# A change to a kernel

A Trainium2 kernel in Tile. Each change is traced through the code before it is run; then its result is given, and at the end why.

## The inputs

From the reference program:

~~~python
D_MODEL = 1024
BATCH = 1
SEQ = 512
DEPTH = 2
CHUNK = 64
EPS = 1e-6
HEAD_DIM = 64
H_A = D_MODEL // (2 * HEAD_DIM)
A_PREV_CHUNKS = 8
MAX_REL_DIST = 256
H_B = D_MODEL // (2 * HEAD_DIM)
H_B_KV = H_B // 4
B_WINDOW = 128
B_PREV_CHUNKS = B_WINDOW // CHUNK
ATTN_PROJ = 3 * H_A * HEAD_DIM + H_B * HEAD_DIM + 2 * H_B_KV * HEAD_DIM
D_INNER = 2 * D_MODEL
SSM_HEAD_DIM = 64
SSM_HEADS = D_INNER // SSM_HEAD_DIM
SSM_GROUPS = 4
SSM_STATE = 128
SSM_CONV = 4
SSD_CHUNK = 64
SSM_CONV_CH = D_INNER + 2 * SSM_GROUPS * SSM_STATE
SSM_PROJ = D_INNER + SSM_CONV_CH + SSM_HEADS
D_FF = ((8 * D_MODEL // 3 + 127) // 128) * 128
FFN_CONV = 3
N_A_LAYERS = DEPTH // 2
N_B_LAYERS = DEPTH - N_A_LAYERS
CONV_WIDTH = 31
DIFF_HEADS = 8
DIFF_HEAD_DIM = 64
DIFF_V_DIM = 2 * DIFF_HEAD_DIM
ROT_DIM = DIFF_HEAD_DIM // 4
ROPE_THETA = 500000.0
Q_BLOCK = 128
MEM_TOKENS = 256
MEM_HEADS = 4
MEM_HEAD_DIM = D_MODEL // MEM_HEADS
FFN_HIDDEN = -(-(8 * D_MODEL) // (3 * 256)) * 256
def setup_inputs(seed=0):
    out = dict(first_inputs(seed))
    for name, value in second_inputs(seed + 1).items():
        if name != "x":
            out[name + "_2"] = value
    return out
def setup_inputs(seed=0):
    import zlib
    import numpy as np
    out = dict(_drawn_inputs(seed))
    spreads = {}
    factors = {'q_norm_a': 7.153,
     'k_norm_a': 7.672,
     'q_norm_b': 5.0,
     'k_norm_b': 4.255,
     'ffn_conv_b': 3.245,
     'norm_mix_2': 5.823,
     'norm_mem_2': 8.0,
     'norm_ffn_2': 4.509,
     'norm_final_2': 25.63,
     'conv_b_pw1_2': 8.0,
     'conv_b_dw_2': 4.812,
     'conv_ln_g_2': 4.957,
     'conv_ln_b_2': 8.0,
     'conv_b_pw2_2': 5.491,
     'kv_norm_2': 6.828,
     'diff_lambda_q1_2': 3.634,
     'diff_lambda_k1_2': 7.067,
     'diff_lambda_k2_2': 7.846,
     'diff_subln_g_2': 170.124,
     'sinks': 64.0}
    for name, (base, spread) in spreads.items():
        noise = np.random.default_rng([zlib.crc32(name.encode()), seed]).standard_normal(out[name].shape)
        drawn = base * np.exp(spread * noise) if base else spread * noise
        out[name] = __import__('jax').numpy.asarray(drawn.astype(out[name].dtype))
    for name, factor in factors.items():
        out[name] = (out[name] * factor).astype(out[name].dtype)
    return out
~~~

## The kernel

This version passes the check below. Parts that the changes do not touch are left out, as marked.

~~~python
import math
from contextlib import ExitStack
import numpy as np
import concourse.bass as bass
import concourse.tile as tile
from concourse import mybir
F32 = mybir.dt.float32
F32R = mybir.dt.float32r
I32 = mybir.dt.int32
AF = mybir.ActivationFunctionType
ALU = mybir.AluOpType
AX = mybir.AxisListType
PSUM = bass.MemoryType.PSUM
P = 128
T = 512
D = 1024
KD = D // P
FF = 2816
KF = FF // P
MT = 256
# ... lines 21 to 45 left out
class WeightStream:
    def __init__(self, k, plan, ahead):
        self.k, self.plan, self.ahead = k, plan, ahead
        self.loaded = 0
        self.split = 0
        self.used = 0
        self.raw, self.ready = {}, {}
    def _load(self, upto):
        k = self.k
        while self.loaded < min(upto, len(self.plan)):
            key, src, kt, n, sp = self.plan[self.loaded]
            raw = k.wpool.tile([P, 1024], F32, tag="raw", name=f"raw{self.loaded}", bufs=k.RAW)
            k.nc.sync.dma_start(out=raw[:, : kt * n].rearrange("p (k n) -> p k n", n=n), in_=src)
            self.raw[self.loaded] = raw
            self.loaded += 1
    def _split(self, upto):
        k = self.k
        while self.split < min(upto, len(self.plan)):
            i = self.split
            key, src, kt, n, sp = self.plan[i]
            raw = self.raw.pop(i)
            m = kt * n
            if sp:
                hi = k.wpool.tile([P, 1024], F32R, tag="whi", name=f"whi{i}", bufs=k.SPL)
                lo = k.wpool.tile([P, 1024], F32R, tag="wlo", name=f"wlo{i}", bufs=k.SPL)
                k.nc.scalar.copy(out=hi[:, :m], in_=raw[:, :m])
                k.nc.vector.tensor_tensor(out=lo[:, :m], in0=raw[:, :m], in1=hi[:, :m].bitcast(F32), op=ALU.subtract)
                v = lambda t: t[:, :m].rearrange("p (k n) -> p k n", n=n)
                self.ready[i] = (v(hi), v(lo))
            else:
                self.ready[i] = (raw[:, :m].rearrange("p (k n) -> p k n", n=n), None)
            self.split += 1
    def get(self, key, ahead=None):
        i = self.used
        assert self.plan[i][0] == key, (self.plan[i][0], key)
        self.used += 1
        ahead = self.ahead if ahead is None else ahead
        self._load(i + 1 + ahead + 1)
        self._split(i + 1 + ahead)
        return self.ready.pop(i)
class K:
# ... lines 87 to 94 stand in the diff
        self.uid = 0
        tp = lambda **kw: ctx.enter_context(tc.tile_pool(**kw))
        self.cpool = tp(name="const", bufs=1)
        self.wpool = tp(name="weights", bufs=1)
        self.xpool = tp(name="resid", bufs=1)
        self.hpool = tp(name="h", bufs=1)
        self.tpool = tp(name="temps", bufs=2)
        self.ps = tp(name="psum", bufs=2, space=PSUM)
        self.acc_tags = ["acc", "tp", "o"]
        self.acc_i = 0
    def name(self, s):
        self.uid += 1
        return f"{s}_{self.uid}"
    def tmp(self, tag, shape=(P, T), dt=F32, bufs=None, pool=None):
        return (pool or self.tpool).tile(list(shape), dt, tag=tag, name=self.name(tag), bufs=bufs or 2)
    def bank(self, tag):
        return self.ps.tile([P, T], F32, tag=tag, name=self.name(tag), bufs=2)
    def acc(self):
        t = self.acc_tags[self.acc_i % len(self.acc_tags)]
        self.acc_i += 1
        return self.bank(t)
    def prm(self, name, i=0, n=1, rows=P):
        o = _OFF[name] + i
        return self.prm_t[:rows, o : o + n]
    def mm(self, out, lhsT, rhs, start, stop):
        self.nc.tensor.matmul(out=out, lhsT=lhsT, rhs=rhs, start=start, stop=stop)
    def tt(self, out, a, b, op, eng=None):
        (eng or self.nc.vector).tensor_tensor(out=out, in0=a, in1=b, op=op)
    def stt(self, out, a, s, b, op0, op1, eng=None):
        (eng or self.nc.vector).scalar_tensor_tensor(out=out, in0=a, scalar=s, in1=b, op0=op0, op1=op1)
    def ts(self, out, a, s1, op0, s2=None, op1=None, eng=None):
        e = eng or self.nc.vector
        if s2 is None:
            e.tensor_scalar(out=out, in0=a, scalar1=s1, scalar2=None, op0=op0)
        else:
            e.tensor_scalar(out=out, in0=a, scalar1=s1, scalar2=s2, op0=op0, op1=op1)
    def act(self, out, a, func, **kw):
        self.nc.scalar.activation(out=out, in_=a, func=func, **kw)
    def split(self, hi, lo, src):
        self.nc.scalar.copy(out=hi, in_=src)
        self.tt(lo, src, hi.bitcast(F32), ALU.subtract)
    def transpose(self, out, in_):
        n = in_.shape[0]
        self.nc.tensor.transpose(out, in_, self.ident[:n, :n])
    def rsqrt(self, out, v, shape, tag, pool=None):
        nc = self.nc
        s = self.tmp("rs_i" + tag, shape, I32, 1, pool)
        t = self.tmp("rs_t" + tag, shape, F32, 1, pool)
        self.ts(s, v.bitcast(I32), 1, ALU.logical_shift_right)
        self.ts(s, s, -1, ALU.mult, 1597463007, ALU.add)
        y = s.bitcast(F32)
        for it in range(3):
            self.stt(t, y, -0.5, y, ALU.mult, ALU.mult)
            self.tt(t, t, v, ALU.mult)
            self.stt(out, t, 1.5, y, ALU.add, ALU.mult)
            y = out
    def block(self, keys, hi, lo, kts, out, first=True, last=True, n=None):
        kk = 0
        tot = len(kts)
        for key in keys:
            whi, wlo = self.ws.get(key)
            for c in range(whi.shape[1]):
                k = kts[kk]
                self.mm(out, whi[:, c, :], hi[k], first and kk == 0, False)
                self.mm(out, whi[:, c, :], lo[k], False, False)
                self.mm(out, wlo[:, c, :], hi[k], False, last and kk == tot - 1)
                kk += 1
        assert kk == tot
    def proj(self, name, j, hi, lo, pt=None):
        pt = self.acc() if pt is None else pt
        self.block([(name, j)], hi, lo, list(range(len(hi))), pt)
        return pt
    def proj2(self, a, b, hi, lo, tags=None, late=1):
        pts = [self.acc() if tags is None else self.bank(tags[i]) for i in range(2)]
        ws = [self.ws.get(a), self.ws.get(b, self.ws.ahead - 1)]
        n = len(hi)
        for ks in (range(n - late), range(n - late, n)):
            for pt, (whi, wlo) in zip(pts, ws):
                for k in ks:
                    self.mm(pt, whi[:, k, :], hi[k], k == 0, False)
                    self.mm(pt, whi[:, k, :], lo[k], False, False)
                    self.mm(pt, wlo[:, k, :], hi[k], False, k == n - 1)
        return pts
    def proj_tok(self, name, half, hi, lo, evac):
        pts = [self.bank(t) for t in ("acc", "acc", "tp", "tp")]
        for c in range(4):
            whi, wlo = self.ws.get((name, half * 4 + c))
            for kc in range(2):
                k = 2 * c + kc
                for t in range(4):
                    sl = slice(t * P, (t + 1) * P)
                    self.mm(pts[t], hi[k][:, sl], whi[:, kc, :], k == 0, False)
                    self.mm(pts[t], hi[k][:, sl], wlo[:, kc, :], False, False)
                    self.mm(pts[t], lo[k][:, sl], whi[:, kc, :], False, k == KD - 1)
        for t in range(4):
            evac(t, pts[t])
    def stats(self, sq):
        pst = self.bank("sc")
        for j in range(4):
            self.mm(pst[:, j : j + 1], sq[:, j * P : (j + 1) * P], self.ones[:, 0:1], True, True)
        return pst
    def rows(self, col, tag="rbc", bufs=2, pool=None):
        pb = self.bank("sc")
        for j in range(4):
            self.mm(pb[:, j * P : (j + 1) * P], col[:, j : j + 1].to_broadcast([P, P]), self.ident, True, True)
        r = self.tmp(tag, bufs=bufs, pool=pool)
        self.nc.scalar.copy(out=r, in_=pb)
        return r
    def rstd_col(self, sq, n, eps):
        pst = self.stats(sq)
        v = self.tmp("v4", (P, 4))
        self.ts(v, pst[:, :4], 1.0 / n, ALU.mult, eps, ALU.add)
        r = self.tmp("r4", (P, 4))
        self.rsqrt(r, v, (P, 4), "4")
        return r
# ... lines 210 to 268 left out
    def attention(self):
        nc, d, tc = self.nc, self.d, self.tc
        ctx = ExitStack()
        with ctx:
# ... lines 273 to 281 left out
            for i, (nm, j) in enumerate(tiles):
# ... lines 283 to 285 left out
                sq = self.tmp("sqt")
# ... lines 287 to 305 left out
            for h in range(8):
                s = mk("strip", bufs=4)
                strips.append(s)
                def fill(h=h, s=s):
# ... lines 310 to 318 left out
            for i, (nm, j) in enumerate(tiles):
                g = {"kb": self.prm("k_norm_b"), "ka": self.prm("k_norm_a"),
                     "qb": gq[:, 1:2], "qa": gq[:, 0:1]}[nm]
                pb = self.bank("sc")
# ... lines 323 to 337 left out
            def info(u):
                kind, j, qt = u
# ... lines 340 to 342 left out
            def s1(u):
                kind, j, qt = u
# ... lines 345 to 351 left out
                for s in range(2):
                    pb = slice(64 * s, 64 * s + 64)
                    self.mm(psc[s][:, :n], q[pb, qt * P : (qt + 1) * P], kk[pb, k0 : k0 + n], True, True)
                for s in range(2):
# ... lines 356 to 358 left out
                    if kind == "a":
                        bias = strips[2 * j + s][0][:, T - n : T]
                        init = 3.0e38
                    else:
                        bias = bst[:, j + 4 * s, 256 - n : 256]
# ... lines 364 to 379 left out
            def s3(u):
                p = st[u][0]
                _, n = info(u)
                pT = self.tmp("att_pT", (P, 2, T), bufs=2, pool=pool)
# ... lines 384 to 392 left out
            ob = {}
            def s4(u):
                kind, j, qt = u
                pT = st.pop(u)[2]
# ... lines 397 to 400 left out
                for c in range(n // P):
                    kt = k0 // P + c
                    for s in range(2):
                        vv = va[:, kt, (2 * j + s) * 64 : (2 * j + s + 1) * 64] if kind == "a" else vb[:, kt, s * 64 : s * 64 + 64]
                        self.mm(o[64 * s : 64 * s + 64, qt * P : (qt + 1) * P], vv, pT[:, s, c * P : (c + 1) * P],
                                c == 0, c == n // P - 1)
                if qt == 3:
                    k = j if kind == "a" else 4 + j
                    tags = (f"qk{9 + j}", f"qk{5 + j}") if kind == "a" else (f"qk{1 + j}", f"olo{j}")
                    self.ohi[k], self.olo[k] = mk(tags[0], dt=F32R), mk(tags[1], dt=F32R)
                    self.split(self.ohi[k], self.olo[k], o)
            self.pipeline(units, [(s1, 0), (s2, 1), (s3, 2), (s4, 3)])
            self.norm_out("attn_out", self.ohi, self.olo, ("norm_ffn", 0))
# ... lines 414 to 425 left out
    def ffn(self, tag, layer, gain, conv):
        nc, tc = self.nc, self.tc
        with tc.tile_pool(name="ffn" + tag, bufs=1, reuse_waits="tile") as pool:
            mk = lambda tag, shape=(P, T), dt=F32, bufs=1: self.tmp(tag, shape, dt, bufs, pool)
# ... lines 430 to 432 left out
            for j in range(KF):
# ... lines 434 to 437 left out
                if conv:
# ... lines 439 to 443 left out
                    self.act(c, g[:, 2:], AF.Identity, scale=w(2), bias=self.prm("ffn_conv_b", layer * KF + j))
                    self.stt(c, g[:, 1 : T + 1], w(1), c, ALU.mult, ALU.add)
                    self.stt(c, g[:, 0:T], w(0), c, ALU.mult, ALU.add)
# ... lines 447 to 450 left out
                if pu is None:
# ... lines 452 to 454 left out
                self.tt(u, u, c, ALU.mult)
                self.split(ahi[j], alo[j], u)
# ... lines 457 to 461 left out
    def merge(self, a, b):
        n, m, j = len(a), len(b), 0
        for i, f in enumerate(a):
            f()
            while j < m and (j + 1) * n <= (i + 1) * m:
                b[j]()
                j += 1
        while j < m:
            b[j]()
            j += 1
    def ssm_dt(self, mk):
        nc = self.nc
        R = (32, T)
        pt = self.acc()
        whi, wlo = self.ws.get(("ssm_dt", 0))
        for k in range(KD):
            self.mm(pt[:32], whi[:, k, :], self.hhi[k], k == 0, False)
            self.mm(pt[:32], whi[:, k, :], self.hlo[k], False, False)
            self.mm(pt[:32], wlo[:, k, :], self.hhi[k], False, k == KD - 1)
        v, e, q, s, r = (mk(n, R) for n in ("y0", "y1", "y2", "y3", "gsq"))
        self.evac(v, pt[:32])
        self.ts(v, v, self.prm("ssm_dt_bias", rows=32), ALU.add)
        self.stt(e, v, -1.0, v, ALU.mult, ALU.min)
        self.act(e, e, AF.Exp)
        self.ts(q, e, 2.0, ALU.add)
        nc.vector.reciprocal(out=r, in_=q)
        self.tt(q, e, r, ALU.mult)
        self.tt(r, q, q, ALU.mult)
        self.ts(s, r, 1.0 / 13, ALU.mult)
        for c in (11, 9, 7, 5, 3):
            self.stt(s, s, 1.0 / c, r, ALU.add, ALU.mult)
        self.stt(s, s, 1.0, q, ALU.add, ALU.mult)
        self.ts(v, v, 0.0, ALU.max)
        dt = e
        self.stt(dt, s, 2.0, v, ALU.mult, ALU.add)
        na = mk("na", (32, 1))
        self.act(na, self.prm("ssm_a_log", rows=32), AF.Exp)
        self.ts(v, dt, na, ALU.mult, -1.0, ALU.mult)
        acs = mk("dt_acs", R)
        for c in range(4):
            sl = slice(c * P, (c + 1) * P)
            nc.vector.tensor_tensor_scan(out=acs[:, sl], data0=self.ones[:32, :], data1=v[:, sl], initial=0.0,
                                         op0=ALU.mult, op1=ALU.add)
        w = q
        for c in range(4):
            sl = slice(c * P, (c + 1) * P)
            self.ts(w[:, sl], acs[:, sl], acs[:, (c + 1) * P - 1 : (c + 1) * P], ALU.subtract)
        self.act(w, w, AF.Exp, scale=-1.0)
        self.tt(w, w, dt, ALU.mult)
        el = mk("dt_el", (32, 4))
        self.act(el, acs.rearrange("p (c l) -> p c l", l=P)[:, :, P - 1], AF.Exp)
        eld = mk("dt_eld", (32, 4, 32))
        self.tt(eld, self.ident[:32, :32].unsqueeze(1).to_broadcast([32, 4, 32]),
                el.unsqueeze(2).to_broadcast([32, 4, 32]), ALU.mult)
        self.acs_hi, self.acs_lo = mk("acs_hi", R, F32R), mk("acs_lo", R, F32R)
        self.split(self.acs_hi, self.acs_lo, acs)
        def tail():
            pt = self.bank("tp")
            for i, t in enumerate((acs, dt, w)):
                for c in range(4):
                    o = (i * 4 + c) * 32
# ... lines 523 to 530 stand in the diff
        with tc.tile_pool(name="ssm", bufs=1, reuse_waits="tile") as pool:
            mk = lambda tag, shape=(P, T), dt=F32, bufs=1: self.tmp(tag, shape, dt, bufs, pool)
            hi, lo = self.hhi, self.hlo
            xs, bt, ct = {}, {}, {}
            def conv_tile(i, store, key, tag, pt=None):
                def f(pt=pt):
                    pt = self.proj("ssm_xbc", i, hi, lo) if pt is None else pt
                    g = mk("cpad", (P, T + 3), bufs=2)
                    nc.vector.memset(g[:, 0:3], 0.0)
                    self.evac(g[:, 3:], pt)
                    w = lambda t: self.prm("ssm_conv_w", t * 24 + i)
                    c = mk(tag, bufs=2)
                    self.act(c, g[:, 3:], AF.Identity, scale=w(3), bias=self.prm("ssm_conv_b", i))
                    for t in (2, 1, 0):
                        self.stt(c, g[:, t : t + T], w(t), c, ALU.mult, ALU.add)
# ... lines 546 to 560 left out
            def out_chunk(g, c):
                def f():
                    whi, wlo = self.ws.get(("ssm_out", 4 * g + c))
                    yh, yl = yn[g]
                    for b in range(2):
                        pt = self.acc()
                        for k in range(4):
                            self.mm(pt, whi[:, 4 * b + k, :], yh[k], k == 0, False)
                            self.mm(pt, whi[:, 4 * b + k, :], yl[k], False, False)
                            self.mm(pt, wlo[:, 4 * b + k, :], yh[k], False, k == 3)
                        n = 2 * c + b
                        if g < 3:
                            self.tt(self.x[n], self.x[n], pt, ALU.add)
# ... lines 574 to 576 left out
            def ssd(g):
# ... lines 578 to 580 left out
                def u0():
                    pt = self.bank("tp")
# ... lines 583 to 585 left out
                    nc.scalar.copy(out=btok, in_=pt)
                    pc = self.bank("tp")
                    for c in range(4):
                        sl = slice(c * P, (c + 1) * P)
                        self.mm(pc[:, sl], B[:, sl], C[:, sl], True, True)
                    cb = mk("cbm")
                    self.tt(cb.rearrange("p (c l) -> p c l", l=P), pc.rearrange("p (c l) -> p c l", l=P),
                            self.tri.unsqueeze(1).to_broadcast([P, 4, P]), ALU.mult)
                    st["btok"], st["cb"] = btok, cb
                def chunk(c):
                    def f():
                        pt = self.bank("tp")
                        for j in range(4):
                            self.transpose(pt[:, j * P : (j + 1) * P], xs[(g, j)][:, c * P : (c + 1) * P])
                        v3 = lambda t: t.rearrange("p (h e) -> p h e", e=64)
                        bc = lambda t: t[:, c, 8 * g : 8 * g + 8].unsqueeze(2).to_broadcast([P, 8, 64])
                        xd = mk(f"xd{c}")
                        self.tt(v3(xd), v3(pt), bc(self.dt_tok), ALU.mult)
                        st["xd", c] = xd
                        if c < 3:
                            xw = mk("xw", bufs=2)
                            self.tt(v3(xw), v3(pt), bc(self.w_tok), ALU.mult)
                            st["xw", c] = xw
                    return f
                def state(c):
                    def f():
                        pt = self.bank("tp")
                        self.mm(pt, st["btok"][:, c * P : (c + 1) * P], st["xw", c], True, True)
                        s = mk(f"s{c}")
                        if c == 0:
                            nc.scalar.copy(out=s, in_=pt)
                        else:
                            v3 = lambda t: t.rearrange("p (h e) -> p h e", e=64)
                            self.tt(v3(s), v3(st["s", c - 1]),
                                    self.el_bc[:, c, 8 * g : 8 * g + 8].unsqueeze(2).to_broadcast([P, 8, 64]), ALU.mult)
                            self.tt(s, s, pt, ALU.add)
                        st["s", c] = s
                    return f
                u.append(u0)
                for c in range(4):
                    u.append(chunk(c))
                    if 1 <= c < 4:
                        u.append(state(c - 1))
                def head_a(e):
                    def f():
                        h = 8 * g + e
                        pb = self.bank("sc")
                        sel = self.identr[:32, h : h + 1].to_broadcast([32, P])
# ... lines 634 to 646 stand in the diff
                def pair_b(j):
                    def f():
                        py = self.bank("o")
                        hs = [(e, slice(64 * (e % 2), 64 * (e % 2) + 64), slice(64 * e, 64 * e + 64)) for e in (2 * j, 2 * j + 1)]
                        for c in range(4):
                            sl = slice(c * P, (c + 1) * P)
                            for e, rows, ec in hs:
                                self.mm(py[rows, sl], st["xd", c][:, ec], st["m", e][:, sl], True, c == 0)
                            if c > 0:
                                for e, rows, ec in hs:
                                    self.mm(py[rows, sl], st["s", c - 1][:, ec], st["ce", e][:, (c - 1) * P : c * P], False, True)
                        y = mk(f"y{j}")
                        self.stt(y, xs[(g, j)], self.prm("ssm_d", 4 * g + j), py, ALU.mult, ALU.add)
                        self.tt(y, y, zs[(g, j)], ALU.mult)
                        yt[(g, j)] = y
                        if j == 0:
                            st["sq"] = mk("gsq")
                            self.act(st["sq"], y, AF.Square)
                        else:
                            s = self.tmp("sqt")
                            self.act(s, y, AF.Square)
                            self.tt(st["sq"], st["sq"], s, ALU.add)
# ... lines 669 to 677 left out
                def norm():
                    rb = self.rows(self.rstd_col(st["sq"], 512, 1e-6), tag="rbg", bufs=1, pool=pool)
                    yh = [mk(f"yh{j}", dt=F32R) for j in range(4)]
                    yl = [mk(f"yl{j}", dt=F32R) for j in range(4)]
                    for j in range(4):
                        y = yt[(g, j)]
                        self.stt(y, y, self.prm("ssm_norm", 4 * g + j), rb, ALU.mult, ALU.mult)
                        self.split(yh[j], yl[j], y)
# ... lines 686 to 688 left out
            pb, pc = self.proj2(("ssm_xbc", 16), ("ssm_xbc", 20), hi, lo)
            tail = self.ssm_dt(mk)
            first = group_proj(0)
            first[0](pb)
# ... lines 693 to 696 left out
            for g in range(4):
                fill = [z_tile(g, j) for j in range(4)]
                if g < 3:
                    fill += group_proj(g + 1)
                if g > 0:
                    fill += [out_chunk(g - 1, c) for c in range(4)]
                late = fill[-self.LATE :] if g == 3 else []
                fill[0]()
                self.merge(ssd(g), fill[1 : len(fill) - len(late)])
# ... lines 706 to 710 left out
    def mem_kv(self, layer, pool, spill=False):
        nc, d = self.nc, self.d
        if not spill:
            self.mT = self.tmp("memT", (P, KD, MT), F32, 1, pool)
            nc.sync.dma_start(out=self.mT, in_=d["memT"].rearrange("k p m -> p k m"))
        else:
            dram = self.ctx.enter_context(self.tc.tile_pool(name="dram", bufs=1, space=bass.MemoryType.DRAM))
            self.kv_dram = [dram.tile([P, KD, MT], F32, name="k1"), dram.tile([P, 2, D], F32, name="v1")]
        mT = self.mT
        if spill:
            kT = v = None
        else:
# ... lines 723 to 741 stand in the diff
            def part(c):
                def f():
                    w, _ = self.ws.get((f"mem_v{layer}", 4 * h + c))
                    if c == 0:
                        st["p"] = [self.acc(), self.acc()]
                    for kc in range(2):
                        k = 2 * c + kc
                        for t in range(2):
                            self.mm(st["p"][t], mT[:, k, t * P : (t + 1) * P], w[:, kc, :], k == 0, k == KD - 1)
# ... lines 751 to 757 stand in the diff
    def conformer(self, fill):
        nc, tc = self.nc, self.tc
        with tc.tile_pool(name="conf", bufs=1, reuse_waits="tile") as pool:
            mk = lambda tag, shape=(P, T), dt=F32, bufs=1: self.tmp(tag, shape, dt, bufs, pool)
            hi, lo = self.hhi, self.hlo
            us, cv = [], []
            for j in range(KD):
                if j == 0:
                    pg, pa = self.proj2(("pw1_gate", 0), ("pw1_a", 0), hi, lo)
                else:
                    pg, pa = self.proj("pw1_gate", j, hi, lo), None
                sg = mk("sg", bufs=2)
                self.evac(sg, pg)
                self.act(sg, sg, AF.Sigmoid, bias=self.prm("b_pw1", KD + j))
                if pa is None:
# ... lines 773 to 777 left out
                self.stt(u[:, 30:], a, self.prm("b_pw1", j), sg, ALU.add, ALU.mult)
                us.append(u)
            for j in range(KD):
                c = mk(f"cv{j}")
                self.act(c, us[j][:, 30:], AF.Identity, scale=self.prm("w_dw", 30 * KD + j), bias=self.prm("b_dw", j))
                cv.append(c)
            def tap(j, t):
                w = self.prm("w_dw", t * KD + j)
                if j in self.POOL_CONV:
                    m = mk("tap", bufs=8)
                    self.act(m, us[j][:, t : t + T], AF.Copy, scale=w)
                    self.tt(cv[j], cv[j], m, ALU.add, eng=nc.gpsimd)
# ... lines 790 to 800 stand in the diff
            self.tt(s1, cv[order[0]], cv[order[1]], ALU.add)
            for j in order[2:]:
                self.tt(s1, s1, cv[j], ALU.add)
            pst = self.stats(s1)
            mu = self.tmp("mu4", (P, 4))
            self.ts(mu, pst[:, :4], 1.0 / D, ALU.mult)
            mub = self.rows(mu, tag="mub", bufs=1, pool=pool)
            for j in range(KD):
                self.tt(cv[j], cv[j], mub, ALU.subtract)
                if j == 0:
                    self.act(s1, cv[j], AF.Square)
                else:
                    q = self.tmp("sqt")
                    self.act(q, cv[j], AF.Square)
                    self.tt(s1, s1, q, ALU.add)
            rb = self.rows(self.rstd_col(s1, D, 1e-5), tag="rbg", bufs=1, pool=pool)
            self.new_h()
            for j in range(KD):
                self.tt(cv[j], cv[j], rb, ALU.mult)
                self.act(cv[j], cv[j], AF.Silu, scale=self.prm("ln_g", j), bias=self.prm("ln_b", j))
                self.split(self.hhi[j], self.hlo[j], cv[j])
            yhi, ylo = self.hhi, self.hlo
            for f in fill[self.FILL_LN :]:
                f()
            for j in range(KD):
                pt = self.proj("pw2", j, yhi, ylo)
                self.stt(self.x[j], pt, self.prm("b_pw2", j), self.x[j], ALU.add, ALU.add)
# ... lines 828 to 832 left out
    def mem(self, layer, kT, v):
        nc, tc = self.nc, self.tc
        with tc.tile_pool(name=f"mem{layer}", bufs=1, reuse_waits="tile") as pool:
            mk = lambda tag, shape=(P, T), dt=F32, bufs=1: self.tmp(tag, shape, dt, bufs, pool)
# ... lines 837 to 843 left out
            q, st, ob, kv = {}, {}, {}, {}
            qs = mk("qs", (P, 4))
            self.ts(qs, self.rcol, 0.0625, ALU.mult)
            def halves(tag, src):
                t = [mk(tag + w, src.shape, F32R, 2) for w in ("hi", "lo")]
                self.split(*t, src)
                return t
            ohi = [mk(f"ohi{k}", dt=F32R) for k in range(8)]
            olo = [mk(f"olo{k}", dt=F32R) for k in range(8)]
            def s1(u):
                kind, h, i = u
                if kind == "q":
# ... lines 856 to 858 left out
                    pt = st["q"][j] if j < 2 else self.proj(f"mem_q{layer}", j, hi, lo, self.bank("o" if j < 4 else "acc"))
                    q[j] = mk("qhi", dt=F32R, bufs=4), mk("qlo", dt=F32R, bufs=4)
                    self.split(*q[j], pt)
                    if i == 0:
                        kv["k", h] = halves("k", kT[:, 2 * h : 2 * h + 2, :])
# ... lines 864 to 866 left out
                psc = self.bank("sc")
                khi, klo = kv["k", h]
                for a in range(2):
                    sl = slice((2 * i + a) * P, (2 * i + a + 1) * P)
                    o = psc[:, a * MT : (a + 1) * MT]
                    for kk in range(2):
                        qhi, qlo = q[2 * h + kk]
                        self.mm(o, qhi[:, sl], khi[:, kk, :], kk == 0, False)
                        self.mm(o, qhi[:, sl], klo[:, kk, :], False, False)
                        self.mm(o, qlo[:, sl], khi[:, kk, :], False, kk == 1)
                nm = self.tmp("att_m2", (P, 2), bufs=4)
                nc.vector.tensor_reduce(out=nm, in_=psc.rearrange("p (a n) -> p a n", a=2), axis=AX.X, op=ALU.max, negate=True)
                self.tt(nm, nm, qs[:, 2 * i : 2 * i + 2], ALU.mult)
                p = mk("p", bufs=2)
                z = self.tmp("att_z2", (P, 2), bufs=4)
                for a in range(2):
                    sl = slice(a * MT, (a + 1) * MT)
                    self.act(p[:, sl], psc[:, sl], AF.Exp, scale=qs[:, 2 * i + a : 2 * i + a + 1], bias=nm[:, a : a + 1],
                             accum_out=z[:, a : a + 1])
                st[u] = [p, z]
            def s2(u):
# ... lines 888 to 890 left out
                r = self.tmp("att_r2", (P, 2), bufs=4)
                nc.vector.reciprocal(out=r, in_=z)
                for a in range(2):
                    sl = slice(a * MT, (a + 1) * MT)
                    self.ts(p[:, sl], p[:, sl], r[:, a : a + 1], ALU.mult)
            def s3(u):
# ... lines 897 to 899 left out
                pt = self.bank("tp")
                for kt in range(2):
                    for a in range(2):
                        o = kt * MT + a * P
                        self.transpose(pt[:, o : o + P], p[:, a * MT + kt * P : a * MT + (kt + 1) * P])
                pT = mk("pThi", dt=F32R, bufs=2), mk("pTlo", dt=F32R, bufs=2)
                self.split(*pT, pt)
                st[u] = pT
            def s4(u):
# ... lines 909 to 911 left out
                phi, plo = st.pop(u)
                vhi, vlo = kv["v", h]
                if i == 0:
                    ob[h] = [self.bank("o"), self.bank("o")]
                for b in range(2):
                    o = ob[h][b][:, i * MT : (i + 1) * MT]
                    for kt in range(2):
                        vs, ks = slice(b * P, (b + 1) * P), slice(kt * MT, (kt + 1) * MT)
                        self.mm(o, vhi[:, kt, vs], phi[:, ks], kt == 0, False)
                        self.mm(o, vhi[:, kt, vs], plo[:, ks], False, False)
                        self.mm(o, vlo[:, kt, vs], phi[:, ks], False, kt == 1)
                if i == 1:
                    for b in range(2):
                        self.split(ohi[2 * h + b], olo[2 * h + b], ob[h][b])
            self.pipeline(units, [(s1, 0), (s2, 1), (s3, 2), (s4, 3)])
# ... lines 927 to 933 stand in the diff
        self.ts(a, n, self.invf, ALU.mult)
        big = 12582912.0
        two_pi = 2.0 * math.pi
        c1 = 6.28125
        c2 = round((two_pi - c1) * 2.0**21) / 2.0**21
        c3 = two_pi - c1 - c2
        self.ts(n, a, 1.0 / two_pi, ALU.mult, big, ALU.add)
        self.ts(n, n, big, ALU.subtract)
        self.stt(r, n, -c1, a, ALU.mult, ALU.add)
        self.stt(r, n, -c2, r, ALU.mult, ALU.add)
        self.stt(r, n, -c3, r, ALU.mult, ALU.add)
        lim = 3.1415925
        cos, sin = mk("rp_cos"), mk("rp_sin")
        self.ts(a, r, lim, ALU.min, -lim, ALU.max)
        self.act(sin, a, AF.Sin)
        self.ts(sin, sin, self.sign, ALU.mult)
        self.ts(r, r, math.pi / 2, ALU.add)
        self.ts(n, r, math.pi, ALU.is_gt, two_pi, ALU.mult)
        self.tt(r, r, n, ALU.subtract)
        self.ts(r, r, lim, ALU.min, -lim, ALU.max)
        self.act(cos, r, AF.Sin)
        return cos, sin
    def diff(self, load):
        nc, tc = self.nc, self.tc
        with tc.tile_pool(name="diff", bufs=1, reuse_waits="tile") as pool:
            mk = lambda tag, shape=(P, T), dt=F32, bufs=1: self.tmp(tag, shape, dt, bufs, pool)
            cos, sin = self.rope(mk)
            self.tt(cos, cos, self.rbc, ALU.mult)
            self.tt(sin, sin, self.rbc, ALU.mult)
            sinq = mk("sinq")
            self.ts(sinq, sin, 0.125, ALU.mult)
            mask = list(range(8, 16)) + list(range(8)) + list(range(16, 32))
            def turn(out, pt, f, eng=None):
                raw, sw = mk("rp_n"), mk("rp_r")
                nc.scalar.copy(out=raw, in_=pt)
                nc.vector.stream_shuffle(sw, raw, mask)
                self.stt(out, pt, f, cos, ALU.mult, ALU.mult)
                if eng is None:
                    self.stt(sw, sw, f, sin, ALU.mult, ALU.mult)
                else:
                    self.tt(sw, sw, sinq, ALU.mult, eng=eng)
                self.tt(out, out, sw, ALU.add, eng=eng)
            lm = mk("lam", (P, 8))
            pr = mk("lamp", (P, 64))
            for i in range(2):
                nc.vector.tensor_tensor_reduce(out=pr, in0=self.prm("lam", 128 * i, 64), in1=self.prm("lam", 128 * i + 64, 64),
                                               scale=1.0, scalar=0.0, op0=ALU.mult, op1=ALU.add, accum_out=lm[:, i : i + 1])
            self.act(lm[:, 2:4], lm[:, 0:2], AF.Exp)
            self.tt(lm[:, 4:5], lm[:, 3:4], lm[:, 2:3], ALU.subtract)
            self.ts(lm[:, 5:6], lm[:, 4:5], LAMBDA_INIT, ALU.subtract)
            nlam = lm[:, 5:6]
            self.ts(lm[:, 6:7], self.prm("subln"), 1.0 - LAMBDA_INIT, ALU.mult)
            gsub = lm[:, 6:7]
            hi, lo = self.hhi, self.hlo
            kT = [mk(f"k{j}") for j in range(8)]
            first = self.proj2(("diff_k", 0), ("diff_k", 1), hi, lo)
            for j in range(8):
                turn(kT[j], first[j] if j < 2 else self.proj("diff_k", j, hi, lo), 1.0)
            v = mk("v", (P, 4, D))
            for h in range(2):
                self.proj_tok("diff_v", h, hi, lo,
                              lambda t, p: self.act(v[:, t, h * T : (h + 1) * T], p, AF.Copy, scale=self.rcol[:, t : t + 1]))
            self.new_h()
            for k in range(KD):
                self.h_tile(k, ("norm_mix_2", KD + k))
            hi, lo = self.hhi, self.hlo
            units = []
            for j in range(8):
                if j == 0:
                    units.append(("q", 0, 0))
# ... lines 1004 to 1010 stand in the diff
                if kind == "q":
                    pt = self.bank("acc")
                    self.proj("diff_q", j, hi, lo, pt)
                    q[j] = mk("q", bufs=3)
                    turn(q[j], pt, 0.125)
                    return
                n = (qt + 1) * P
                st[u] = []
                z = self.tmp("att_z2", (P, 2), bufs=4)
                for c in range(2):
                    pb = slice(64 * c, 64 * c + 64)
                    psc = self.bank("sc")
                    self.mm(psc[:, :n], q[j][pb, qt * P : (qt + 1) * P], kT[j][pb, :n], True, True)
                    sc = mk("sc", bufs=2)
                    nm = self.tmp("att_m", (P, 1), bufs=4)
                    nc.vector.tensor_tensor_reduce(out=sc[:, :n], in0=psc[:, :n], in1=self.dmask[:, T - n :], scale=-1.0,
                                                   scalar=3.0e38, op0=ALU.add, op1=ALU.min, accum_out=nm)
                    p = mk("p", bufs=4)
                    self.act(p[:, :n], sc[:, :n], AF.Exp, scale=-1.0, bias=nm, accum_out=z[:, c : c + 1])
                    st[u].append(p)
                st[u].append(z)
            def s2(u):
# ... lines 1033 to 1036 left out
                r = self.tmp("att_r2", (P, 2), bufs=4)
                nc.vector.reciprocal(out=r, in_=z)
                self.tt(r[:, 1:2], r[:, 1:2], nlam, ALU.mult)
                self.act(p0[:, :n], p0[:, :n], AF.Copy, scale=r[:, 0:1])
                self.stt(p0[:, :n], p1[:, :n], r[:, 1:2], p0[:, :n], ALU.mult, ALU.add)
            def s3(u):
                if u[0] == "q":
                    return
                n = (u[2] + 1) * P
                p = st[u][0]
                pt = self.bank("tp")
                for c in range(0, n, P):
                    self.transpose(pt[:, c : c + P], p[:, c : c + P])
                pT = mk("pT", bufs=2)
                nc.scalar.copy(out=pT[:, :n], in_=pt[:, :n])
                st[u] = pT
            def s4(u):
                kind, j, qt = u
                if kind == "q":
                    return
# ... lines 1057 to 1081 stand in the diff
    def final(self):
        for k in range(KD):
            eng = self.nc.gpsimd if k in (1, 4, 6) else self.nc.vector
            self.tt(self.x[k], self.x[k], self.rbc, ALU.mult, eng=eng)
            (self.nc.sync if k % 2 else self.nc.scalar).dma_start(out=self.out[k], in_=self.x[k])
    def dump(self):
        for k in range(KD):
            self.nc.sync.dma_start(out=self.out[k], in_=self.x[k])
    def weights_plan(self):
        d, plan = self.d, []
        def blk(name, arr, js, keys=None, split=True):
            a = d[arr]
            for i, j in enumerate(js):
                plan.append(((name, i if keys is None else keys[i]), a[j], a.shape[2], a.shape[3], split))
# ... lines 1096 to 1098 left out
        def ffn(tag, g, u, dn):
# ... lines 1100 to 1102 left out
            for j in range(KD):
                for c, (k0, k1) in enumerate(((0, 8), (8, 16), (16, 22))):
# ... lines 1105 to 1122 left out
        def memkv(l):
            blk(f"mem_k{l}", f"mem_k{l}", range(8), split=False)
            blk(f"mem_v{l}", f"mem_v{l}", range(8), split=False)
# ... lines 1126 to 1139 left out
    def run(self):
# ... lines 1141 to 1154 left out
        with self.tc.tile_pool(name="kv0", bufs=1, reuse_waits="tile") as kv:
            kT, v, fill = self.mem_kv(0, kv)
            _, _, fill1 = self.mem_kv(1, kv, True)
            self.conformer(fill + fill1)
            if self.stop == 5:
                return self.dump()
            self.mem(0, kT, v)
# ... lines 1162 to 1166 left out
        with self.tc.tile_pool(name="kv1", bufs=1, reuse_waits="tile") as kv:
            kT = self.tmp("memK", (P, KD, MT), F32, 1, kv)
            v = self.tmp("memV", (P, 2, D), F32, 1, kv)
            def load():
                self.nc.sync.dma_start(out=kT, in_=self.kv_dram[0])
                self.nc.sync.dma_start(out=v, in_=self.kv_dram[1])
# ... lines 1173 to 1175 left out
            self.mem(1, kT, v)
# ... lines 1177 to 1188 left out
def _blk(w, n=P):
    w = np.asarray(w)
    k, m = w.shape
    return np.ascontiguousarray(w.reshape(k // P, P, m // n, n).transpose(2, 1, 0, 3))
def _mov(w):
    w = np.asarray(w)
    k, m = w.shape
    return np.ascontiguousarray(w.reshape(k // 256, 2, P, m // 512, 512).transpose(3, 0, 2, 1, 4)).reshape(-1, P, 2, 512)
def _constants():
    c = np.zeros((P, NCST), np.float32)
    p = np.arange(P)
    def put(name, a):
        c[:, _COFF[name] : _COFF[name] + a.shape[1]] = a
# ... lines 1202 to 1292 left out
~~~

## The check

Each version is built for the chip and then run in the instruction-level simulator with its race detector on. The run must end, and the outputs must be finite and agree with the reference within bounds. A version can fail by a data race, a semaphore race, a deadlock, NaN or inf, wrong values, a read of memory that it has not written, or a refusal by the build. The simulator fills memory that was never written with NaN and refuses most reads of bytes that still belong to an earlier tile. Tile gives a tile its slot at its first write; tiles of one tag take their slots in the order in which the code first writes them, while other ready work may be reordered; a deadlock over slots is found when the kernel is built.

## Change 1, to the kernel above

~~~diff
--- before.py
+++ after.py
@@ -87,8 +87,12 @@
     RAW = 3
     SPL = 3
     FILL_LN = 24
+    FILL_STEP = 2.8
+    FILL_OFF = 35
+    FILL_LEAD = 8
     LATE = 2
-    POOL_CONV = (0, 3)
+    SEG_ACT = (3,)
+    POOL_CONV = (0, 3, 6)
     def __init__(self, ctx, tc, d, out, stop=None):
         self.ctx, self.tc, self.nc, self.d, self.out = ctx, tc, tc.nc, d, out
         self.stop = stop
@@ -523,8 +527,10 @@
                     self.transpose(pt[:, o : o + 32], t[:, c * P : (c + 1) * P])
             self.mm(pt[:, 384:512], self.ones[:32, :], eld.rearrange("p a b -> p (a b)"), True, True)
             tok = mk("dt_tok", (P, 4, 4, 32))
-            nc.scalar.copy(out=tok.rearrange("p a b c -> p (a b c)"), in_=pt)
-            self.acs_tok, self.dt_tok, self.w_tok, self.el_bc = (tok[:, i] for i in range(4))
+            flat = tok.rearrange("p a b c -> p (a b c)")
+            self.act(flat[:, :P], pt[:, :P], AF.Copy, scale=-1.0)
+            nc.scalar.copy(out=flat[:, P:], in_=pt[:, P:])
+            self.nacs_tok, self.dt_tok, self.w_tok, self.el_bc = (tok[:, i] for i in range(4))
         return tail
     def ssm(self):
         nc, d, tc = self.nc, self.d, self.tc
@@ -634,13 +640,19 @@
                         self.mm(pb, sel, self.acs_hi, True, False)
                         self.mm(pb, sel, self.acs_lo, False, True)
                         m = mk("seg", bufs=3)
+                        ce = mk("ce", (P, 384), bufs=3)
+                        self.act(ce, pb[:, P:], AF.Exp)
                         for c in range(4):
                             sl = slice(c * P, (c + 1) * P)
-                            self.ts(m[:, sl], pb[:, sl], self.acs_tok[:, c, h : h + 1], ALU.subtract, 0.0, ALU.min)
-                        ce = mk("ce", (P, 384), bufs=3)
-                        self.act(ce, pb[:, P:], AF.Exp)
-                        self.act(m, m, AF.Exp)
-                        self.tt(m, m, st["cb"], ALU.mult)
+                            if e % 4 in self.SEG_ACT:
+                                self.act(m[:, sl], pb[:, sl], AF.Exp, bias=self.nacs_tok[:, c, h : h + 1])
+                            else:
+                                self.ts(m[:, sl], pb[:, sl], self.nacs_tok[:, c, h : h + 1], ALU.add, 0.0, ALU.min)
+                        if e % 4 in self.SEG_ACT:
+                            self.stt(m, m, 1.0, st["cb"], ALU.min, ALU.mult)
+                        else:
+                            self.act(m, m, AF.Exp)
+                            self.tt(m, m, st["cb"], ALU.mult)
                         self.tt(ce, ce, C[:, P:], ALU.mult, eng=nc.gpsimd)
                         st["m", e], st["ce", e] = m, ce
                     return f
@@ -723,19 +735,19 @@
             kT = self.tmp("memK", (P, KD, MT), F32, 1, pool)
             v = self.tmp("memV", (P, 2, D), F32, 1, pool)
         def put(dst, dram, pt):
-            if not spill:
-                nc.scalar.copy(out=dst, in_=pt)
-            else:
-                t = self.tmp("kvout", pt.shape, F32, 2, pool)
-                nc.scalar.copy(out=t, in_=pt)
-                nc.scalar.dma_start(out=dram, in_=t)
+            if spill:
+                dst = self.tmp("kvout", pt.shape, F32, 2, pool)
+            i = nc.scalar.copy(out=dst, in_=pt)
+            if spill:
+                nc.scalar.dma_start(out=dram, in_=dst)
+            return i
         def kblock(j):
             def f():
                 w, _ = self.ws.get((f"mem_k{layer}", j))
                 pt = self.acc()
                 for k in range(KD):
                     self.mm(pt[:, :MT], w[:, k, :], mT[:, k, :], k == 0, k == KD - 1)
-                put(None if spill else kT[:, j, :], self.kv_dram[0][:, j, :] if spill else None, pt[:, :MT])
+                return put(None if spill else kT[:, j, :], self.kv_dram[0][:, j, :] if spill else None, pt[:, :MT])
             return f
         def vhalf(h):
             st = {}
@@ -751,7 +763,8 @@
                     if c == 3:
                         for t in range(2):
                             sl = slice(h * T, (h + 1) * T)
-                            put(None if spill else v[:, t, sl], self.kv_dram[1][:, t, sl] if spill else None, st["p"][t])
+                            i = put(None if spill else v[:, t, sl], self.kv_dram[1][:, t, sl] if spill else None, st["p"][t])
+                        return i
                 return f
             return [part(c) for c in range(4)]
         return kT, v, [kblock(j) for j in range(KD)] + vhalf(0) + vhalf(1)
@@ -790,11 +803,24 @@
                 else:
                     self.stt(cv[j], us[j][:, t : t + T], w, cv[j], ALU.mult, ALU.add)
             rest = [j for j in range(KD) if j not in self.POOL_CONV]
-            for js in [self.POOL_CONV] + [rest[i : i + 2] for i in range(0, len(rest), 2)]:
+            for js in [rest[i : i + 2] for i in range(0, len(rest), 2)]:
                 for t in range(30):
                     for j in js:
                         tap(j, t)
-            for f in fill[: self.FILL_LN]:
+            taps = [(j, t) for t in range(30) for j in self.POOL_CONV[:2]]
+            taps += [(j, t) for j in self.POOL_CONV[2:] for t in range(30)]
+            n, at = 0, {}
+            for i, (j, t) in enumerate(taps):
+                prev = at.pop(i, None)
+                if prev is None:
+                    tap(j, t)
+                else:
+                    with tc.issue_after(prev.ins):
+                        tap(j, t)
+                while n < self.FILL_LN and n * self.FILL_STEP <= i - self.FILL_OFF:
+                    at[i + self.FILL_LEAD] = fill[n]()
+                    n += 1
+            for f in fill[n : self.FILL_LN]:
                 f()
             s1 = mk("s1")
             order = [j for j in range(KD) if j not in self.POOL_CONV] + list(self.POOL_CONV)
@@ -927,7 +953,7 @@
             self.norm_out(f"mem_o{layer}", ohi, olo, ("norm_ffn_2", layer), 2)
     def rope(self, mk):
         nc, d = self.nc, self.d
-        pi = mk("osq", dt=I32)
+        pi = mk("sinq", dt=I32)
         nc.sync.dma_start(out=pi, in_=d["pos"].broadcast_to([P, T]))
         a, n, r = mk("orb"), mk("rp_n"), mk("rp_r")
         nc.vector.tensor_copy(out=n, in_=pi)
@@ -1004,7 +1030,7 @@
                 if j < 7:
                     units.append(("q", j + 1, 0))
                 units += [("s", j, qt) for qt in range(4)]
-            q, st, ob = {}, {}, {}
+            q, st, ob, ss, rc = {}, {}, {}, {}, {}
             ohi, olo = [], []
             def s1(u):
                 kind, j, qt = u
@@ -1057,25 +1083,29 @@
                 pT = st.pop(u)
                 if qt == 0:
                     ob[j] = self.bank("o")
+                    ss[j] = mk("oss", (P, 4), bufs=2)
+                o = ob[j][:, qt * P : (qt + 1) * P]
                 for kt in range(qt + 1):
-                    self.mm(ob[j][:, qt * P : (qt + 1) * P], v[:, kt, j * P : (j + 1) * P], pT[:, kt * P : (kt + 1) * P],
-                            kt == 0, kt == qt)
-                if qt == 3:
-                    sq = mk("osq")
-                    self.act(sq, ob[j], AF.Square)
-                    st["sq", j] = sq
+                    self.mm(o, pT[:, kt * P : (kt + 1) * P], v[:, kt, j * P : (j + 1) * P], kt == 0, kt == qt)
+                self.act(mk("osq", (P, P), bufs=2), o, AF.Square, accum_out=ss[j][:, qt : qt + 1])
             def s5(u):
                 if u[0] == "s" and u[2] == 3:
-                    st["rc", u[1]] = self.rstd_col(st["sq", u[1]], P, 1e-5)
+                    self.ts(ss[u[1]], ss[u[1]], 1.0 / P, ALU.mult, 1e-5, ALU.add)
+                    rc[u[1]] = mk("orc", (P, 4), bufs=2)
+                    self.rsqrt(rc[u[1]], ss[u[1]], (P, 4), "4")
             def s6(u):
                 if u[0] == "s" and u[2] == 3:
                     j = u[1]
-                    rb = self.rows(st["rc", j], tag="orb", bufs=1, pool=pool)
-                    o = mk("osq")
-                    self.stt(o, ob[j], gsub, rb, ALU.mult, ALU.mult)
+                    o = mk("orb")
+                    v3 = lambda t: t.rearrange("p (q d) -> p q d", q=4)
+                    self.tt(v3(o), v3(ob[j]), rc[j].rearrange("p (q d) -> p q d", d=1).to_broadcast([P, 4, P]), ALU.mult)
+                    pt = self.bank("tp")
+                    for c in range(0, T, P):
+                        self.transpose(pt[:, c : c + P], o[:, c : c + P])
                     ohi.append(mk(f"k{j}", dt=F32R))
                     olo.append(mk(f"olo{j}", dt=F32R))
-                    self.split(ohi[j], olo[j], o)
+                    self.act(ohi[j], pt, AF.Copy, scale=gsub)
+                    self.stt(olo[j], pt, gsub, ohi[j].bitcast(F32), ALU.mult, ALU.subtract)
             self.pipeline(units, [(s1, 0), (s2, 1), (s3, 2), (s4, 3), (s5, 4), (s6, 5)])
             load()
             self.norm_out("diff_o", ohi, olo, ("norm_mem_2", 1))
~~~

### Trace

1. Hunks in order.
- Constants: FILL_STEP, FILL_OFF, FILL_LEAD, SEG_ACT; POOL_CONV gains 6.
- `tail`: the first 128 columns of `tok` are stored negated; the name becomes `nacs_tok`.
- `head_a`: heads with e % 4 == 3 take Exp straight from PSUM with a bias and are clamped afterwards. Touches tags `seg`, `ce` and bank `sc`.
- `put`, `kblock`, `part`: return the copy instruction.
- `conformer`: tap order, fills between taps, `tc.issue_after`.
- `rope`: `pi` moves from tag `osq` to `sinq`.
- `diff`: s4 operands swapped, new `oss` and `orc`, smaller `osq`; s6 scales by token, transposes through `tp`, then splits.

2. `tail`. Are exactly the acs columns negated? Transposes go to `o = (i * 4 + c) * 32`. For i=0 that is 0..127, for i=1 128..255, for i=2 256..383; the matmul fills 384..511. `flat[:, :P]` takes i=0 and `flat[:, P:]` takes the other 384 columns. Every column is written once. `tok[:, 0]` is [P,4,32], so `nacs_tok[:, c, h : h + 1]` is [P,1]. Another reader of `acs_tok` could stand only in left-out lines; the printed reader was renamed.

3. `head_a`, ordinary e. `pb + (-acs)` with min 0 equals the old subtract. `ce` merely moved earlier; bufs=3 and the order of first writes across tags raise nothing.

4. `head_a`, e=3 and 7. Value: Exp(pb + nacs), then `(m min 1.0) * cb`. For a non-positive exponent this is the old value; for a positive one, exp > 1 clamps to 1, which is exp(min(.,0)). So finite results agree. ScalarE reads PSUM and takes a [P,1] SBUF bias, which is legal; the DVE instruction has both inputs in SBUF.

5. Can the unclamped Exp overflow? At columns l < s of a 128-token chunk the exponent is the sum of dt*A over up to 127 tokens. Above about 88.7 the fp32 result is +inf. Then min(inf, 1.0) = 1, times the `tri`-masked 0 of `cb` gives 0, so no NaN follows and the output stays finite. But an inf on the way would count if the check watches intermediates. `ssm_a_log` and `ssm_dt_bias` are drawn in code not printed, and neither is in `factors`. With dt near 0.03 and A near 8 the sum is about 30; with dt 0.1 and A 16 it is above 200. This cannot be settled from the printed lines and remains the main numerical risk.

6. `put` with spill: `dst` is rebound to `kvout`, copied, then sent by DMA, as before. Without spill it is one copy. `part` returns `i` only under `c == 3`, otherwise None. `kblock` always returns one.

7. Conformer loop by hand. `rest` = [1,2,4,5,7], giving pairs [1,2], [4,5], [7]. `taps` holds 60 entries for tiles 0 and 3 interleaved by t, then 30 for tile 6: 90 in all. Each (j,t) appears once across the two loops, with t ascending per tile. First trips: i=0..34 give a negative right side, so no fill. i=35: 0 <= 0, so fill[0] runs and at[43] is set. i=36 and 37: 2.8 <= 1, 2 false; i=38: 2.8 <= 3, so fill[1], at[46]. i=89: 54 allows n=19 (53.2), already taken at i=89 itself, so 20 fills ran. at[97] is never popped, harmlessly. The remainder `fill[20:24]` follows, and `fill[24:]` is later as before. Keys cannot collide, because the step exceeds 1.

8. Is the weight order kept? `ws.get` asserts keys. Taps take no weights, so fills still consume in sequence. Fills 8..15 are `mem_v` parts: fill 8 has c=0 and takes two accs; no tap takes a bank between parts 0 and 3. A None in `at` gives a plain `tap`, so the None case closes at `if prev is None`.

9. Could `issue_after` close a cycle? The edge holds the ScalarE instruction of tap i+8 behind the copy of a fill traced 8 taps earlier. That copy needs its matmuls, which need a `raw` slot released by older matmuls and an acc bank freed by older copies. `tap` tiles rotate through 8 slots freed by gpsimd adds of older taps. Each of these chains leads back to fills or taps traced earlier, so they close no cycle. The gpsimd add gets no edge, being on another engine, but still follows `m` by data.

10. GpSimd on tile 6: `cv[6]` and `m` are both SBUF fp32, legal. The order for `s1` is computed from POOL_CONV, so 6 is summed once, at the end.

11. `rope`. `pi` in `sinq` is read by the first `tensor_copy`; the float `sinq` is first written after `rope` returns, in a 1-buffer slot of the same 2048 bytes. The reader is long before it. `a` in `orb` dies at the Sin activations, before any s6.

12. s4 shapes. `pT` block is [keys, queries] as lhsT, v block is [keys, 128 dv] as rhs: output [queries, dv] in columns qt*128. Keys kt run 0..qt with start at 0 and stop at qt. Each group finishes before the next opens in the bank, so clearing bits over the bank loses no partial sum. Square reads the block before the next matmul group: Tile's bank tracker orders the two engines. `accum_out` fills ss[:, qt]; all four columns exist by qt=3.

13. s5 scales `ss` in place by 1/128, adds 1e-5, then rsqrt into `orc`. It runs one tick after the last s4. The q unit between heads puts s4 of (j+1, 0) two ticks after s4 of (j,3), alongside s6 of j. For j=7 nothing follows. Two `o` banks, two `oss` and two `orc` cover this.

14. s6. `rc[j]` viewed [P,4,1] broadcasts to [P,4,128]: token row q, tile qt gets its own factor. One PSUM input only. Transposing each block gives [dv, tokens] in `tp`, the layout the projection expects. `gsub` is per partition dv, now applied after the transpose, correctly. `ohi` = pt*gsub rounded; `olo` = pt*gsub - ohi on VectorE, one PSUM input. Tag `k{j}` is free since kT[j] was last read in s1 of (j,3). `v` is not shadowed by `v3`.

15. Space: `osq` goes from 2048 to 1024 bytes; `oss` and `orc` are tiny. No growth elsewhere.

16. Weighing. No race, cycle, unwritten read or layout fault was found. The riskiest rewritten access is `o` in s6 reading `ob[j]`, closed by the two `o` banks, as the transposes go into `tp`. The open doubt is overflow of the unclamped Exp in step 5, which the min with 1.0 keeps out of the outputs. The forecast is a pass, with inf on the way as the alternative.

Verdict before the run: it passes the check (chance of passing: 70 in 100).

### Result

The version produced NaN or inf.

~~~text
NonfiniteError: dt.float32@sc_822_5641_set:[[512, 128], [1, 128]]_acted has 1733 nonfinite elements, 10.577392578125%
~~~

## Trying a fix

Step 5 found this: Exp overflows before its clamp. The `sc_822_5641` block has rows of 512 and 128 columns, fitting `pb[:, sl]`; 1733 of 16384 elements is the 10.577%. The clamp must precede Exp: ScalarE can take `Relu(acs - pb)`, then Exp with scale -1, which needs positive acs.

~~~diff
--- before.py
+++ after.py
@@ -529,7 +529,6 @@
             tok = mk("dt_tok", (P, 4, 4, 32))
             flat = tok.rearrange("p a b c -> p (a b c)")
-            self.act(flat[:, :P], pt[:, :P], AF.Copy, scale=-1.0)
-            nc.scalar.copy(out=flat[:, P:], in_=pt[:, P:])
-            self.nacs_tok, self.dt_tok, self.w_tok, self.el_bc = (tok[:, i] for i in range(4))
+            nc.scalar.copy(out=flat, in_=pt)
+            self.acs_tok, self.dt_tok, self.w_tok, self.el_bc = (tok[:, i] for i in range(4))
         return tail
     def ssm(self):
@@ -646,12 +645,9 @@
                             sl = slice(c * P, (c + 1) * P)
                             if e % 4 in self.SEG_ACT:
-                                self.act(m[:, sl], pb[:, sl], AF.Exp, bias=self.nacs_tok[:, c, h : h + 1])
+                                self.act(m[:, sl], pb[:, sl], AF.Relu, scale=-1.0, bias=self.acs_tok[:, c, h : h + 1])
                             else:
-                                self.ts(m[:, sl], pb[:, sl], self.nacs_tok[:, c, h : h + 1], ALU.add, 0.0, ALU.min)
-                        if e % 4 in self.SEG_ACT:
-                            self.stt(m, m, 1.0, st["cb"], ALU.min, ALU.mult)
-                        else:
-                            self.act(m, m, AF.Exp)
-                            self.tt(m, m, st["cb"], ALU.mult)
+                                self.ts(m[:, sl], pb[:, sl], self.acs_tok[:, c, h : h + 1], ALU.subtract, 0.0, ALU.min)
+                        self.act(m, m, AF.Exp, scale=-1.0 if e % 4 in self.SEG_ACT else 1.0)
+                        self.tt(m, m, st["cb"], ALU.mult)
                         self.tt(ce, ce, C[:, P:], ALU.mult, eng=nc.gpsimd)
                         st["m", e], st["ce", e] = m, ce
~~~

`-Relu(acs - pb)` equals `min(pb - acs, 0)`, so every exponent given to Exp is at most zero and no result exceeds 1. The subtraction for e = 3 and 7 stays on ScalarE, and no tile or byte is added. The new risk is the Relu form itself; the larger one is that this early stop hid a fault in the conformer fills or in `diff`, whose traced steps found none. Chance of passing: 80 in 100.

The patched version passed the check.

The run confirms that with the clamp before Exp the check passes, and so do the other hunks together, though none was tested alone; the patched version was not run on a chip. The patch cures the fault and adds no ordering. It gives up the negated `nacs_tok` and the Exp straight from PSUM: heads 3 and 7 of a group take four Relu instructions and one Exp. "Positive acs" means the stored value unnegated; its entries are negative.

## Why change 1 failed

For column l and partition s the exponent acs[l] - acs[s] is positive where l < s, which is 8128 entries of a block, and beyond about 88.7 fp32 Exp gives inf. Before the change `ALU.subtract, 0.0, ALU.min` bounded each exponent at zero. The check lists "NaN or inf" among the failures, and a nonfinite result of Exp on the way fails even if a later instruction would erase it.

By the code's arithmetic min(inf, 1.0) is 1 and the masked `cb` entry is 0, so the product would be finite.

The trace in hindsight. Step 5 found the place and the arithmetic, then left it as something that "cannot be settled from the printed lines". Step 16 wrote that the min with 1.0 "keeps out of the outputs", as if only outputs counted. A forecast of a pass needed either exponents below 88.7 or a check that looks only at outputs, and the trace established neither.

The exact draws of `ssm_a_log` and `ssm_dt_bias` are not printed. Still, the removed order bounded the exponent for any draw, and that should have outweighed a pass.

Step 13 has a slip: a q unit sits between heads only up to head 6. Before head 7 there is none, so s4 of its first tile comes one tick after s4 of (6, 3), before s6 of head 6. Two `o` banks still cover it, and the patched version passed with these lines unchanged.

To carry over. When a change moves a clamp from before an Exp to after it, bound the exponent over the masked entries too, with the longest running sum, and treat an inf in the Exp's result as a failure, even where a later instruction would erase it.
